# A change to a kernel

A Trainium2 kernel in Tile. Each change is traced through the code before it is run; then its result is given, and at the end why.

## The inputs

From the reference program:

~~~python
D_MODEL = 1024
BATCH = 1
SEQ = 1024
DEPTH = 2
N_A_LAYERS = DEPTH // 2
N_B_LAYERS = DEPTH - N_A_LAYERS
D_FF = 4 * D_MODEL
A_HEADS = 4
A_QK_DIM = D_MODEL // (2 * A_HEADS)
A_V_DIM = D_MODEL // A_HEADS
A_CHUNK = 64
A_Q_COLS = A_HEADS * A_QK_DIM
A_V_COLS = A_HEADS * A_V_DIM
A_IN_COLS = 2 * A_Q_COLS + 2 * A_V_COLS + 2 * A_HEADS
B_HEADS = 8
B_HEAD_DIM = D_MODEL // (2 * B_HEADS)
B_V_DIM = 2 * B_HEAD_DIM
B_Q_COLS = B_HEADS * 2 * B_HEAD_DIM
B_K_COLS = B_HEADS * 2 * B_HEAD_DIM
B_KV_COLS = B_K_COLS + B_HEADS * B_V_DIM
Q_BLOCK = 128
ROPE_THETA = 500000.0
ROPE_DIM = B_HEAD_DIM // 4
NORM_EPS = 1e-6
SUBLN_EPS = 1e-5
kernel_name = "yoco_mlstm_diffattn_hybrid"
~~~

The reference program's inputs, by name, type and shape:

~~~text
x: float32 [1, 1024, 1024]
c: float32 [1, 1024]
positions: int32 [1, 1024]
ada_w: float32 [2, 1024, 6144]
ada_b: float32 [2, 6144]
norm_mix_g: float32 [2, 1024]
norm_mlp_g: float32 [2, 1024]
mlp_w_up: float32 [2, 1024, 4096]
mlp_w_down: float32 [2, 4096, 1024]
mlstm_w_in: float32 [1, 1024, 3080]
mlstm_b_gates: float32 [1, 2, 4]
mlstm_head_g: float32 [1, 1024]
mlstm_w_out: float32 [1, 1024, 1024]
kv_norm_g: float32 [1024]
kv_ada_w: float32 [1024, 2048]
kv_ada_b: float32 [2048]
kv_w: float32 [1024, 2048]
diff_w_q: float32 [1, 1024, 1024]
diff_lambda: float32 [1, 4, 64]
diff_subln_g: float32 [1, 128]
diff_w_out: float32 [1, 1024, 1024]
final_norm_g: float32 [1024]
~~~

## The kernel

This version passes the check below. Parts that the changes do not touch are left out, as marked.

~~~python
import math
from contextlib import ExitStack
import concourse.bass as bass
import concourse.tile as tile
from concourse import mybir
from concourse._compat import with_exitstack
F32 = mybir.dt.float32
F32R = mybir.dt.float32r
I32 = mybir.dt.int32
AF = mybir.ActivationFunctionType
ALU = mybir.AluOpType
AX = mybir.AxisListType
PSUM = bass.MemoryType.PSUM
DRAM = bass.MemoryType.DRAM
P = 128
T = 1024
D = 1024
NB = D // P
HT = 512
# ... lines 20 to 22 left out
BH, BD, BV = 8, 64, 128
FFG = (6, 6, 5, 5, 5, 5)
LN_EXP = "natural_log_exp_and_others"
NG = 2 * AH
EPS = 1e-6
SUB_EPS = 1e-5
LAM_INIT = 0.8 - 0.6 * math.exp(-0.3 * (2 - 1))
BIG = 1e30
V_ADAB, V_KVB, V_NMIX, V_NMLP, V_KVN, V_FIN, V_HEAD, V_SUB, V_FREQ = 0, 96, 112, 128, 144, 152, 160, 168, 169
# ... lines 32 to 38 stand in the diff
    cp = ctx.enter_context(tc.tile_pool(name="cp", bufs=1))
    rawp = ctx.enter_context(tc.tile_pool(name="rawp", bufs=3))
    wp = ctx.enter_context(tc.tile_pool(name="wp", bufs=3))
    dr = ctx.enter_context(tc.tile_pool(name="dr", bufs=1, space=DRAM))
    pools = {}
    def gps():
        return pools["g"].tile([P, HT], F32, tag="g", name="gps")
    def nps():
        return pools["n"].tile([P, HT], F32, tag="n", name="nps")
    def ctile(shape, name, dt=F32):
# ... lines 49 to 62 stand in the diff
    epsc = ctile([P, 1], "epsc")
    dve.memset(epsc, EPS)
    yh = ctile([P, 2, NB, HT], "yh", F32R)
    yl = ctile([P, 2, NB, HT], "yl", F32R)
# ... lines 67 to 73 stand in the diff
    kdr = dr.tile([2, 2 * BH, BD, T], F32, tag="kdr", name="kdr")
    qdr = dr.tile([2 * BH, 2, BD, T], F32, tag="qdr", name="qdr")
    vdr = dr.tile([2, BH, P, NC, BV], F32, tag="vdr", name="vdr")
    def silu(dst, src, tmp):
        act.activation(tmp, src, AF.Sigmoid)
        dve.tensor_tensor(out=dst, in0=src, in1=tmp, op=ALU.mult)
    stmp = rawp.tile([P, D], F32, tag="raw", name="stmp")
# ... lines 81 to 90 stand in the diff
        ang = rp.tile([P, w], F32, tag="ang", name="ang")
        cos = rp.tile([P, w], F32, tag="cos", name="cos")
        sin = rp.tile([P, w], F32, tag="sin", name="sin")
        dve.tensor_copy(out=ang, in_=pi)
        dve.tensor_scalar(out=ang, in0=ang, scalar1=vc[:, V_FREQ:V_FREQ + 1], scalar2=None, op0=ALU.mult)
        MAGIC = 12582912.0
        dve.tensor_scalar(out=cos, in0=ang, scalar1=float(1.0 / (2 * math.pi)), scalar2=None, op0=ALU.mult)
        dve.tensor_scalar(out=cos, in0=cos, scalar1=MAGIC, scalar2=None, op0=ALU.add)
# ... lines 99 to 102 left out
        for cc in (c1, c2, c3):
            dve.scalar_tensor_tensor(ang, cos, -cc, ang, ALU.mult, ALU.add)
        lim = 3.1415925
        dve.tensor_scalar(out=ang, in0=ang, scalar1=lim, scalar2=-lim, op0=ALU.min, op1=ALU.max)
        act.activation(sin, ang, AF.Sin)
        dve.scalar_tensor_tensor(ang, ang, -1.0, ang, ALU.mult, ALU.max)
        dve.tensor_scalar(out=ang, in0=ang, scalar1=-1.0, scalar2=math.pi / 2, op0=ALU.mult, op1=ALU.add)
        last = act.activation(cos, ang, AF.Sin)
        for j, t in enumerate((cos, sin)):
# ... lines 112 to 125 stand in the diff
        for _ in range(k):
            if pend:
                n = pend.pop(0)
                ada_tile(n)
                if n % 8 == 7:
                    ada_bias(n)
    def mcol(l, which, nb):
        return mod[:, l * 48 + which * 8 + nb:l * 48 + which * 8 + nb + 1]
    def scale_cols(slot, sc0, g0):
        dve.scalar_tensor_tensor(acol[:, slot, :], mod[:, sc0:sc0 + 8], 1.0, vc[:, g0:g0 + 8], ALU.add, ALU.mult)
    def split(ph, pl, src):
        act.copy(out=ph, in_=src)
        dve.tensor_tensor(out=pl, in0=src, in1=f32(ph), op=ALU.subtract)
    def wload(src, shape, nbg=1):
        r = rawp.tile(shape, F32, tag="raw", name="wraw")
        sp.dma_start(out=r, in_=src)
        h = wp.tile(shape, F32R, tag="wh", name="wh")
        l = wp.tile(shape, F32R, tag="wl", name="wl")
        split(h, l, r)
        bgwork(nbg)
        return h, l
    def mm3(ps, wh, wl, a, b, first, last):
# ... lines 148 to 177 stand in the diff
            half, o = tb // 4, (tb % 4) * P
            for k in range(NB):
                wh, wl = ws[k // 4]
                a, b = yh[:, half, k, o:o + P], yl[:, half, k, o:o + P]
                pe.matmul(ps, lhsT=a, rhs=wh[:, k % 4], start=k == 0, stop=False)
# ... lines 183 to 188 stand in the diff
        else:
# ... lines 190 to 198 stand in the diff
        act.activation(r, ps, AF.Ln, bias=epsc, scale=1.0 / D)
        act.activation(r, r, AF.Exp, scale=-0.5)
        act.activation(q, r, AF.Square)
        dve.tensor_scalar(out=v, in0=ps, scalar1=1.0 / D, scalar2=EPS, op0=ALU.mult, op1=ALU.add)
        dve.scalar_tensor_tensor(v, q, -0.5, v, ALU.mult, ALU.mult)
        dve.scalar_tensor_tensor(r, v, 1.5, r, ALU.add, ALU.mult)
        return r
    def modulate1(np_, xt, rb, half, k, a, b, on_act=False):
        z = np_.tile([P, HT], F32, tag="s", name="z")
        dve.tensor_tensor(out=z, in0=xt[:, half, k], in1=rb, op=ALU.mult)
        act.activation(yh[:, half, k], z, AF.Identity, bias=b, scale=a)
        if on_act:
            act.activation(z, z, AF.Identity, bias=b, scale=a)
        else:
            dve.tensor_scalar(out=z, in0=z, scalar1=a, scalar2=b, op0=ALU.mult, op1=ALU.add)
        dve.tensor_tensor(out=yl[:, half, k], in0=z, in1=f32(yh[:, half, k]), op=ALU.subtract)
    def modulate(np_, xt, rb, half, slot, shift):
        for k in range(NB):
            modulate1(np_, xt, rb, half, k, acol[:, slot, k:k + 1], shift(k))
    def rstd_small(lp2, d1, n):
# ... lines 219 to 221 left out
        act.activation(r, r, AF.Exp, scale=-0.5)
        dve.tensor_tensor(out=w2, in0=r, in1=r, op=ALU.mult)
        dve.scalar_tensor_tensor(w2, w2, -0.5, d1, ALU.mult, ALU.mult)
        dve.scalar_tensor_tensor(r, w2, 1.5, r, ALU.add, ALU.mult)
        return r
    def load_x(xt, src):
        for half in range(2):
            for k in range(0, NB, 4):
                sp.dma_start(out=xt[:, half, k:k + 4], in_=src[:, half, k:k + 4])
# ... lines 231 to 236 stand in the diff
    kT = mp.tile([P, AH, T], F32, tag="kT", name="kT")
# ... lines 238 to 277 stand in the diff
                if nb < AH:
# ... lines 279 to 289 stand in the diff
        def v_out(h):
            off = NG if h == 0 else 0
            def f(tb, ps):
                act.copy(out=va[:, tb, h, 0:DV], in_=ps[:, off:])
                if h == 0:
                    dve.tensor_tensor(out=gt[:, tb], in0=ps[:, 0:NG], in1=bgt, op=ALU.add)
            return f
        token_major(w_v0, DV + NG, v_out(0))
# ... lines 298 to 303 left out
        act.activation(t0, t0, AF.Exp, scale=-1.0)
# ... lines 305 to 330 left out
        lp2 = ph.enter_context(tc.tile_pool(name="lp2", bufs=2))
        ps = pm.tile([P, HT], F32, tag="mb", name="mps")
        for j, (sel, src) in enumerate(((C_TRI, lf), (C_LO, lf), (C_HI, lf), (C_LAST, m))):
# ... lines 334 to 345 left out
        act.activation(em, m, AF.Exp, scale=-1.0)
        def recurrence(h):
            C = None
            for half in range(2):
# ... lines 350 to 357 left out
                qs = lp2.tile([P, 4, P], F32, tag="qs", name="qs")
# ... lines 359 to 372 left out
                kw = lp2.tile([P, 4, P], F32, tag="kw", name="kw")
# ... lines 374 to 398 left out
                dve.scalar_tensor_tensor(d1, d1, EPS, d1, ALU.mult, ALU.mult)
                dve.scalar_tensor_tensor(d1, ss, 1.0 / DV, d1, ALU.mult, ALU.add)
                dve.tensor_scalar(out=d1, in0=d1, scalar1=1e-37, scalar2=None, op0=ALU.max)
                r = rstd_small(lp2, d1, 4)
                dve.tensor_tensor(out=va[:, chs, h, 0:DV], in0=va[:, chs, h, 0:DV],
# ... lines 404 to 410 stand in the diff
            recurrence(h)
            if h + 1 < AH:
                token_major(w_v[h], DV, v_out(h + 1))
        gemm([w_o[n] for n in range(8)], NB, yhk, ylk, o_out)
    mps.close()
    def residual(np_, xt, gcol, norm):
        def f(g, half, pss):
            for i, ps in enumerate(pss):
                nb = g + i
                dve.scalar_tensor_tensor(xt[:, half, nb], ps, gcol(nb), xt[:, half, nb], ALU.mult, ALU.add)
# ... lines 421 to 431 stand in the diff
            hl = hp.tile([P, 2, max(FFG), HT], F32R, tag="hl", name="hl")
            f0, d0 = 0, 0
            for gi, n in enumerate(FFG):
                def up_out(g, half, pss):
                    for i, ps in enumerate(pss):
                        j = g + i
                        r = np_.tile([P, HT], F32, tag="s", name="r")
                        act.activation(r, ps, AF.Relu)
                        act.activation(hh[:, half, j], r, AF.Square)
# ... lines 441 to 446 stand in the diff
                    d0 += P * P * n
                last = gi == len(FFG) - 1
# ... lines 449 to 455 stand in the diff
        np_ = ph.enter_context(tc.tile_pool(name="np" + name, bufs=4))
        pools["g"] = ph.enter_context(tc.tile_pool(name="pg" + name, bufs=4, space=PSUM))
        pools["n"] = ph.enter_context(tc.tile_pool(name="pn" + name, bufs=3, space=PSUM))
# ... lines 459 to 488 stand in the diff
        return
    rps = ExitStack()
    scr = rps.enter_context(tc.tile_pool(name="scr", bufs=2, side="right"))
    cos = scr.tile([P, T], F32, tag="cos", name="cos", bufs=1)
    sin = scr.tile([P, T], F32, tag="sin", name="sin", bufs=1)
    for j, t in enumerate((cos, sin)):
        sp.dma_start(out=t, in_=tdr[j].partition_broadcast(16))
    def rope_out(dst, scale):
        def f(g, half, pss):
            tsl = slice(half * HT, half * HT + HT)
            def store(nb, src, sc):
                h = scr.tile([P, HT], F32R, tag="sh", name="sh")
                l = scr.tile([P, HT], F32R, tag="sl", name="sl")
                if sc != 1.0:
                    act.mul(out=h, in_=src, mul=sc)
                    dve.scalar_tensor_tensor(l, src, sc, f32(h), ALU.mult, ALU.subtract)
                else:
                    split(h, l, src)
                for s, t in ((0, h), (1, l)):
                    sp.dma_start(out=dst(s)[:, nb * 8:nb * 8 + 8, tsl], in_=f32(t))
            if g == 0:
                a, b = pss
                r1 = scr.tile([P, HT], F32, tag="r1", name="r1", bufs=1)
                r2 = scr.tile([P, HT], F32, tag="r2", name="r2", bufs=1)
                t = scr.tile([P, HT], F32, tag="t", name="t", bufs=1)
                dve.tensor_tensor(out=r1, in0=a, in1=cos[:, tsl], op=ALU.mult)
                dve.tensor_tensor(out=t, in0=b, in1=sin[:, tsl], op=ALU.mult)
                dve.tensor_tensor(out=r1, in0=r1, in1=t, op=ALU.subtract)
                dve.tensor_tensor(out=r2, in0=b, in1=cos[:, tsl], op=ALU.mult)
                dve.tensor_tensor(out=t, in0=a, in1=sin[:, tsl], op=ALU.mult)
                dve.tensor_tensor(out=r2, in0=r2, in1=t, op=ALU.add)
                store(0, r1, scale)
                store(1, r2, scale)
            else:
                for i, ps in enumerate(pss):
                    store(g + i, ps, scale)
        return f
    def v_store(cc):
        def f(tb, ps):
            h = scr.tile([P, 2, BV], F32R, tag="sh", name="vh")
            l = scr.tile([P, 2, BV], F32R, tag="sl", name="vl")
            split(h, l, ps.rearrange("p (h v) -> p h v", h=2))
            for s, t in ((0, h), (1, l)):
                for j in range(2):
# ... lines 533 to 551 stand in the diff
    gsub = ctile([P, 1], "gsub")
    with ExitStack() as ph:
        lamp = ph.enter_context(tc.tile_pool(name="lamp", bufs=1))
        lpt = lamp.tile([P, 4, BD], F32, tag="lpt", name="lpt")
        sp.dma_start(out=lpt, in_=lp.partition_broadcast(P))
        lam = lamp.tile([P, 2], F32, tag="lam", name="lam")
        for j in range(2):
            dve.tensor_tensor_reduce(lpt[:, 2 * j], lpt[:, 2 * j], lpt[:, 2 * j + 1], 1.0, 0.0, ALU.mult, ALU.add,
                                     lam[:, j:j + 1])
        act.activation(lam, lam, AF.Exp)
# ... lines 562 to 570 stand in the diff
                a = kp.tile([P, kl], F32R, tag=f"ka{f}", name="ka")
                b = kp.tile([P, kl], F32R, tag=f"kb{f}", name="kb")
                q = kp.tile([P, HT], F32R, tag=f"q{f}", name="q")
                sp.dma_start(out=f32(q), in_=qdr[g, :, :, half * HT:half * HT + HT].rearrange("s d t -> (s d) t"))
                for s, t in ((0, a), (1, b)):
                    for dup in range(2):
                        sp.dma_start(out=f32(t[dup * BD:dup * BD + BD]), in_=kdr[s, g, :, 0:kl])
                ka.append(a)
                kb.append(b)
                qs.append(q)
            vh = kp.tile([P, kl // P, BV], F32R, tag="vh", name="vh", bufs=1)
# ... lines 582 to 629 stand in the diff
            act.activation(sq, ops, AF.Square)
            ps = pt.tile([P, HT], F32, tag="tp", name="sps", bufs=2)
            for qb in range(4):
                pe.matmul(ps[:, qb * 2:qb * 2 + 2], lhsT=sq[:, qb * P:qb * P + P], rhs=one[:, 0:2],
                          start=True, stop=True)
            v = ap_.tile([P, 4], F32, tag="v", name="v")
            dve.scalar_tensor_tensor(v, ls[:, 0], SUB_EPS, ls[:, 0], ALU.mult, ALU.mult)
            dve.scalar_tensor_tensor(v, ps[:, 0:8].rearrange("p (q w) -> p q w", w=2)[:, :, 0], 1.0 / BV, v,
                                     ALU.mult, ALU.add)
            r = rstd_small(ap_, v, 4)
            ps = pt.tile([P, HT], F32, tag="tp", name="rps", bufs=2)
            for qb in range(4):
# ... lines 642 to 647 stand in the diff
            ap_ = ph.enter_context(tc.tile_pool(name=f"ap{half}", bufs=2))
# ... lines 649 to 657 stand in the diff
                    for i, ps in enumerate(pss):
                        nb = g + i
                        s = ap_.tile([P, HT], F32, tag="xs", name="xs")
                        sp.dma_start(out=s, in_=xdr[:, hf, nb])
                        dve.scalar_tensor_tensor(s, ps, mcol(1, 2, nb), s, ALU.mult, ALU.add)
                        sp.dma_start(out=xdr[:, hf, nb], in_=s)
                        if nb == 0:
                            act.activation(acc[hf], s, AF.Square)
                        else:
# ... lines 667 to 687 stand in the diff
    f = np.float32
    o = {}
    def cont(v):
        return np.ascontiguousarray(v)
    def station(w):
        n = w.shape[1] // P
        return cont(w.reshape(NB, P, n, P).transpose(2, 1, 0, 3))
    def moving(w, cols):
        n = w.shape[1] // cols
        return cont(w.reshape(2, 4, P, n, cols).transpose(3, 0, 2, 1, 4))
    def col(v):
# ... lines 699 to 705 stand in the diff
    cst = np.zeros((P, 8, P), f)
    cst[:, C_ID] = np.eye(P)
    cst[:, C_TRI] = np.where((s >= 64) & (s <= t), 1.0, 0.0) - np.where((s < 64) & (t < s), 1.0, 0.0)
    cst[:, C_LO] = s < 64
    cst[:, C_HI] = s >= 64
    cst[:, C_LAST] = s == P - 1
    cst[:, C_ONE] = 1.0
    cst[:, C_CAUS] = np.where(s <= t, 0.0, BIG)
    cst[:, C_NEG] = np.where(t <= s, 0.0, -BIG)
    o["cst"] = cst
    freq = np.power(f(500000.0), -np.arange(0, 16, 2, dtype=f) / f(16), dtype=f)
    freq[6:] = np.nextafter(freq[6:], f(0))
    vec = [col(a["ada_b"].reshape(-1)), col(a["kv_ada_b"]), col(a["norm_mix_g"].reshape(-1)),
           col(a["norm_mlp_g"].reshape(-1)), col(a["kv_norm_g"]), col(a["final_norm_g"]),
           col(a["mlstm_head_g"][0]), col(a["diff_subln_g"][0]), freq[i // 16][:, None]]
    o["vec"] = cont(np.concatenate(vec, axis=1))
# ... lines 722 to 729 stand in the diff
    o["w_v"] = moving(w[:, 1280:2048], DV)
    o["w_o"] = station(w[:, 2048:3072])
    o["w_mo"] = station(a["mlstm_w_out"][0])
    def rotated(w):
        return w.reshape(D, 2 * BH, 8, 8).transpose(0, 2, 1, 3).reshape(D, D)
    kw = a["kv_w"]
    o["w_kv"] = station(rotated(kw[:, 0:1024]))
    o["w_vb"] = moving(kw[:, 1024:], 256)
    o["w_q"] = station(rotated(a["diff_w_q"][0]))
    o["w_do"] = station(a["diff_w_out"][0])
    o["w_up"] = np.stack([station(a["mlp_w_up"][l]) for l in range(2)])
    dn = []
    for l in range(2):
        r, parts = 0, []
        for n in FFG:
            g = a["mlp_w_down"][l][r * P:(r + n) * P].reshape(n, P, NB, P).transpose(2, 1, 0, 3)
            parts.append(g.reshape(-1))
            r += n
# ... lines 748 to 754 stand in the diff
    import numpy as np
    import concourse.bacc as _bacc
    from concourse.bass_utils import run_bass_kernel_spmd as _run
    laid = _layout(inputs)
    nc = _bacc.Bacc("TRN2", target_bir_lowering=False, num_devices=1)
    arrays, args = {}, []
    for name in _INS:
        v = np.ascontiguousarray(laid[name])
        arrays[f"in_{name}_dram"] = v
        args.append(nc.dram_tensor(f"in_{name}_dram", v.shape, mybir.dt.from_np(v.dtype), kind="ExternalInput").ap())
    args.append(nc.dram_tensor("out_0_dram", _OUT, F32, kind="ExternalOutput").ap())
# ... lines 766 to 770 left out
~~~

## The check

Each version is built for the chip and then run in the instruction-level simulator with its race detector on. The run must end, and the outputs must be finite and agree with the reference within bounds. A version can fail by a data race, a semaphore race, a deadlock, NaN or inf, wrong values, a read of memory that it has not written, or a refusal by the build. The simulator fills memory that was never written with NaN and refuses most reads of bytes that still belong to an earlier tile. Tile gives a tile its slot at its first write; tiles of one tag take their slots in the order in which the code first writes them, while other ready work may be reordered; a deadlock over slots is found when the kernel is built. The race detector takes semaphore waits and drains, with what follows from them, as order. Queue order serves between TensorE's matmuls and transposes, except in the row-tile case below; on another engine it does not order a compute instruction's write after an earlier compute instruction's read, whatever the distance. It also counts as data races, when nothing orders them, two engines on one PSUM bank and 32-partition quadrant, reads included; two matmuls from different row tiles of one tiling mode into one bank and quadrant; and two Pool instructions in which different Q7 cores both read or both write the same 16 partitions, the cores being counted from each operand's start partition. A wait on an engine's compute instruction covers its earlier compute instructions. Most reads of SBUF or PSUM bytes last written under another tensor's name are refused, padding included.

## Change 1, to the kernel above

~~~diff
--- before.py
+++ after.py
@@ -32,7 +32,7 @@
 NVEC = 170
 C_ID, C_TRI, C_LO, C_HI, C_LAST, C_ONE, C_CAUS, C_NEG = range(8)
 @with_exitstack
-def tile_yoco(ctx: ExitStack, tc: tile.TileContext, x, c, ccol, pos, cst, vec, bg, lp, ada, ada_s,
+def tile_yoco(ctx: ExitStack, tc: tile.TileContext, x, c, pos, cst, vec, bg, lp, ada,
               w_in, w_v0, w_v, w_o, w_mo, w_kv, w_vb, w_q, w_do, w_up, w_dn, out, stop=None):
     nc = tc.nc
     pe, act, dve, sp = nc.tensor, nc.scalar, nc.vector, nc.sync
@@ -49,14 +49,11 @@
         return cp.tile(shape, dt, tag=name, name=name)
     def f32(ap):
         return ap.bitcast(F32)
-    cc_ = ctile([P, NB], "ccol")
-    sp.dma_start(out=cc_, in_=ccol)
     sil = ctile([P, D], "sil")
     sp.dma_start(out=sil, in_=c.partition_broadcast(P))
     vc = ctile([P, NVEC], "vc")
     sp.dma_start(out=vc, in_=vec)
     cs = ctile([P, 8, P], "cs")
-    sp.dma_start(out=cs, in_=cst)
     ident, one = cs[:, C_ID], cs[:, C_ONE]
     identr = ctile([P, P], "identr", F32R)
     negr = ctile([P, P], "negr", F32R)
@@ -67,7 +64,6 @@
     acc = [ctile([P, HT], f"acc{h}") for h in range(2)]
     mod = ctile([P, 112], "mod")
     acol = ctile([P, 5, NB], "acol")
-    sc2 = ctile([P, NB, 2], "sc2")
     tdr = dr.tile([2, 8, T], F32, tag="tdr", name="tdr")
     osig = dr.tile([NB, P, 2, HT], F32, tag="osig", name="osig")
     xdr = dr.tile([P, 2, NB, HT], F32, tag="xdr", name="xdr")
@@ -81,10 +77,6 @@
     silu(sil, sil, stmp)
     with ExitStack() as ph:
         rp = ph.enter_context(tc.tile_pool(name="rp", bufs=1))
-        ct = rp.tile([P, NB], F32, tag="ct", name="ct")
-        silu(cc_, cc_, ct)
-        for j in range(2):
-            dve.tensor_copy(out=sc2[:, :, j], in_=cc_)
         w = T // 16
         pi = rp.tile([P, w], I32, tag="pi", name="pi")
         sp.dma_start(out=pi, in_=pos.rearrange("(c t) -> c t", t=w).partition_broadcast(8))
@@ -112,14 +104,12 @@
             sp.dma_start(out=tdr[j].rearrange("f (c t) -> (f c) t", t=w), in_=t)
     with tc.issue_after(last.ins):
         act.preload_act_table_set(LN_EXP)
-    act.copy(out=identr, in_=ident)
-    act.copy(out=negr, in_=cs[:, C_NEG])
     def ada_bias(n):
         dve.tensor_tensor(out=mod[:, n - 7:n + 1], in0=mod[:, n - 7:n + 1],
                           in1=vc[:, V_ADAB + n - 7:V_ADAB + n + 1], op=ALU.add)
     def ada_tile(n):
         r = rawp.tile([P, D], F32, tag="raw", name="adar")
-        sp.dma_start(out=r, in_=ada[n - 4])
+        sp.dma_start(out=r, in_=ada[n])
         dve.tensor_tensor_reduce(r, r, sil, 1.0, 0.0, ALU.mult, ALU.add, mod[:, n:n + 1])
     pend = [n for n in range(16, 48)] + [n for n in range(96, 112)] + [n for n in range(48, 96)]
     def bgwork(k=1):
@@ -148,30 +138,35 @@
         pe.matmul(ps, lhsT=wh, rhs=a, start=first, stop=False)
         pe.matmul(ps, lhsT=wh, rhs=b, start=False, stop=False)
         pe.matmul(ps, lhsT=wl, rhs=a, start=False, stop=last)
-    def gemm(srcs, nk, ah, al, consume, nbg=1, halves=(0, 1), width=2, merged=False):
-        for g in range(0, len(srcs), width):
-            n = min(width, len(srcs) - g)
-            ws = [wload(srcs[g + i], [P, nk, P], nbg) for i in range(n)]
-            if merged and g == 0:
-                pss = {h: [gps() for _ in range(n)] for h in halves}
+    def gemm_steps(srcs, nk, ah, al, consume, nbg=1, halves=(0, 1), width=2, merged=False, hooks=None, pre=None):
+        groups = [list(range(g, min(g + width, len(srcs)))) for g in range(0, len(srcs), width)]
+        def load(g):
+            return [wload(srcs[i], [P, nk, P], nbg) for i in g]
+        nxt = pre or load(groups[0])
+        for gi, g in enumerate(groups):
+            ws, n = nxt, len(g)
+            if hooks and gi in hooks:
+                hooks[gi]()
+            passes = [halves] if merged and gi == 0 else [(h,) for h in halves]
+            for pi, hs in enumerate(passes):
+                pss = {h: [gps() for _ in range(n)] for h in hs}
                 for k in range(nk):
-                    for h in halves:
+                    for h in hs:
                         for i in range(n):
                             mm3(pss[h][i], ws[i][0][:, k], ws[i][1][:, k], ah(h, k), al(h, k), k == 0, k == nk - 1)
-                for h in halves:
-                    consume(g, h, pss[h])
-                continue
-            for h in halves:
-                pss = [gps() for _ in range(n)]
-                for k in range(nk):
-                    for i in range(n):
-                        mm3(pss[i], ws[i][0][:, k], ws[i][1][:, k], ah(h, k), al(h, k), k == 0, k == nk - 1)
-                consume(g, h, pss)
+                    if k == 0 and pi == 0 and gi + 1 < len(groups):
+                        nxt = load(groups[gi + 1])
+                    yield
+                for h in hs:
+                    consume(g[0], h, pss[h])
+    def gemm(*args, **kw):
+        for _ in gemm_steps(*args, **kw):
+            pass
     def yhk(half, k):
         return yh[:, half, k]
     def ylk(half, k):
         return yl[:, half, k]
-    def token_major(src, w, consume, nbg=1):
+    def token_major(src, w, consume, nbg=1, hook=None):
         ws = [wload(src[j], [P, 4, w], nbg) for j in range(2)]
         for tb in range(NC):
             ps = gps()[:, :w]
@@ -183,6 +178,8 @@
                 pe.matmul(ps, lhsT=a, rhs=wl[:, k % 4], start=False, stop=False)
                 pe.matmul(ps, lhsT=b, rhs=wh[:, k % 4], start=False, stop=k == NB - 1)
             consume(tb, ps)
+            if tb == 3 and hook:
+                hook()
     def sumsq(np_, src, half, first):
         if first:
             act.activation(acc[half], src, AF.Square)
@@ -190,9 +187,10 @@
             s = np_.tile([P, HT], F32, tag="s", name="sq")
             act.activation(s, src, AF.Square)
             dve.tensor_tensor(out=acc[half], in0=acc[half], in1=s, op=ALU.add)
-    def rstd_of(np_, half):
-        ps = nps()
-        pe.matmul(ps, lhsT=one, rhs=acc[half], start=True, stop=True)
+    def rstd_of(np_, half, ps=None):
+        if ps is None:
+            ps = nps()
+            pe.matmul(ps, lhsT=one, rhs=acc[half], start=True, stop=True)
         v = np_.tile([P, HT], F32, tag="s", name="nv")
         q = np_.tile([P, HT], F32, tag="s", name="nq")
         r = np_.tile([P, HT], F32, tag=f"rb{half}", name="rb", bufs=1)
@@ -231,6 +229,46 @@
     def finish(xt):
         for half in range(2):
             sp.dma_start(out=out[:, half], in_=xt[:, half])
+    start = ExitStack()
+    xp = start.enter_context(tc.tile_pool(name="xp", bufs=1, side="right"))
+    np_ = start.enter_context(tc.tile_pool(name="np0", bufs=4, side="right"))
+    pools["g"] = start.enter_context(tc.tile_pool(name="pg0", bufs=4, space=PSUM))
+    pools["n"] = start.enter_context(tc.tile_pool(name="pn0", bufs=2, space=PSUM))
+    xt = xp.tile([P, 2, NB, HT], F32, tag="x", name="x")
+    with ExitStack() as ph:
+        ap0 = ph.enter_context(tc.tile_pool(name="ap0", bufs=8))
+        def ada_pair(k):
+            for n in (k, 8 + k):
+                r = ap0.tile([P, D], F32, tag="r", name="adar")
+                sp.dma_start(out=r, in_=ada[n])
+                dve.tensor_tensor_reduce(r, r, sil, 1.0, 0.0, ALU.mult, ALU.add, mod[:, n:n + 1])
+            dve.tensor_tensor(out=mod[:, k:k + 9:8], in0=mod[:, k:k + 9:8],
+                              in1=vc[:, V_ADAB + k:V_ADAB + k + 9:8], op=ALU.add)
+            dve.scalar_tensor_tensor(acol[:, 0, k:k + 1], mod[:, 8 + k:9 + k], 1.0, vc[:, V_NMIX + k:V_NMIX + k + 1],
+                                     ALU.add, ALU.mult)
+        def norm0(half):
+            ps = nps()
+            for k in range(NB):
+                q = np_.tile([P, HT], F32, tag="s", name="sq")
+                act.activation(q, xt[:, half, k], AF.Square)
+                pe.matmul(ps, lhsT=one, rhs=q, start=k == 0, stop=k == NB - 1)
+            return rstd_of(np_, half, ps)
+        for k in range(3):
+            ada_pair(k)
+        for k in range(0, NB, 4):
+            sp.dma_start(out=xt[:, 0, k:k + 4], in_=x[:, 0, k:k + 4])
+        sp.dma_start(out=cs, in_=cst)
+        pre = [wload(w_in[n], [P, NB, P], 0) for n in range(2)]
+        for k in range(0, NB, 4):
+            sp.dma_start(out=xt[:, 1, k:k + 4], in_=x[:, 1, k:k + 4])
+        act.copy(out=identr, in_=ident)
+        act.copy(out=negr, in_=cs[:, C_NEG])
+        rbs = [norm0(0), norm0(1)]
+        for k in range(NB):
+            if k >= 3:
+                ada_pair(k)
+            for half in range(2):
+                modulate1(np_, xt, rbs[half], half, k, acol[:, 0, k:k + 1], mod[:, k:k + 1], True)
     mps = ExitStack()
     mp = mps.enter_context(tc.tile_pool(name="mp", bufs=1))
     qT = mp.tile([P, AH, T], F32, tag="qT", name="qT")
@@ -238,40 +276,7 @@
     gt = mp.tile([P, NC, NG], F32, tag="gt", name="gt")
     bgt = mp.tile([P, NG], F32, tag="bgt", name="bgt")
     sp.dma_start(out=bgt, in_=bg.partition_broadcast(P))
-    with ExitStack() as ph1:
-        xp = ph1.enter_context(tc.tile_pool(name="xp", bufs=1, side="right"))
-        np_ = ph1.enter_context(tc.tile_pool(name="np0", bufs=4, side="right"))
-        pools["g"] = ph1.enter_context(tc.tile_pool(name="pg0", bufs=4, space=PSUM))
-        pools["n"] = ph1.enter_context(tc.tile_pool(name="pn0", bufs=2, space=PSUM))
-        xt = xp.tile([P, 2, NB, HT], F32, tag="x", name="x")
-        load_x(xt, x)
-        rbs = []
-        for half in range(2):
-            for k in range(NB):
-                sumsq(np_, xt[:, half, k], half, k == 0)
-            rbs.append(rstd_of(np_, half))
-        for k in range(NB):
-            if k % 2 == 0:
-                r = rawp.tile([P, NB, P], F32, tag="raw", name="adas")
-                sp.dma_start(out=r, in_=ada_s[k // 2])
-                ps = nps()
-                for j in range(NB):
-                    pe.matmul(ps[:, 0:2], lhsT=r[:, j], rhs=sc2[:, j], start=j == 0, stop=j == NB - 1)
-                dve.tensor_tensor(out=mod[:, k:k + 1], in0=ps[:, 0:1], in1=vc[:, V_ADAB + k:V_ADAB + k + 1], op=ALU.add)
-            else:
-                r = rawp.tile([P, D], F32, tag="raw", name="adar")
-                sp.dma_start(out=r, in_=ada[k // 2])
-                dve.tensor_tensor_reduce(r, r, sil, 1.0, 0.0, ALU.mult, ALU.add, mod[:, k:k + 1])
-                dve.tensor_tensor(out=mod[:, k:k + 1], in0=mod[:, k:k + 1], in1=vc[:, V_ADAB + k:V_ADAB + k + 1],
-                                  op=ALU.add)
-            r = rawp.tile([P, D], F32, tag="raw", name="adar")
-            sp.dma_start(out=r, in_=ada[4 + k])
-            dve.tensor_tensor_reduce(r, r, sil, 1.0, 0.0, ALU.mult, ALU.add, mod[:, 8 + k:9 + k])
-            a = acol[:, 0, k:k + 1]
-            dve.tensor_tensor(out=a, in0=mod[:, 8 + k:9 + k], in1=vc[:, V_ADAB + 8 + k:V_ADAB + 9 + k], op=ALU.add)
-            dve.scalar_tensor_tensor(a, a, 1.0, vc[:, V_NMIX + k:V_NMIX + k + 1], ALU.add, ALU.mult)
-            for half in range(2):
-                modulate1(np_, xt, rbs[half], half, k, a, mod[:, k:k + 1], True)
+    with start:
         def qk_out(g, half, pss):
             for i, ps in enumerate(pss):
                 nb = g + i
@@ -279,11 +284,13 @@
                     act.copy(out=qT[:, nb, half * HT:half * HT + HT], in_=ps)
                 else:
                     act.mul(out=kT[:, nb - AH, half * HT:half * HT + HT], in_=ps, mul=float(DK ** -0.5))
-        gemm([w_in[n] for n in range(8)], NB, yhk, ylk, qk_out, merged=True)
+        gemm([w_in[n] for n in range(8)], NB, yhk, ylk, qk_out, merged=True, pre=pre)
+        bgwork(2)
     vps = ExitStack()
     vp = vps.enter_context(tc.tile_pool(name="vp", bufs=1, side="right"))
     va = vp.tile([P, NC, AH, VW], F32, tag="va", name="va")
     dve.memset(va[:, :, :, DV:], 1.0)
+    gp = vps.enter_context(tc.tile_pool(name="gp", bufs=3, side="right"))
     with ExitStack() as ph:
         pools["g"] = ph.enter_context(tc.tile_pool(name="pg1", bufs=3, space=PSUM))
         pm = ph.enter_context(tc.tile_pool(name="pm", bufs=1, space=PSUM))
@@ -404,7 +411,7 @@
                                   in1=r.unsqueeze(2).to_broadcast([P, 4, DV]), op=ALU.mult)
         def o_out(g, half, pss):
             for i, ps in enumerate(pss):
-                s = lp2.tile([P, HT], F32, tag="os", name="os", bufs=3)
+                s = lp2.tile([P, HT], F32, tag="os", name="os")
                 act.copy(out=s, in_=ps)
                 sp.dma_start(out=osig[g + i, :, half], in_=s)
         for h in range(AH):
@@ -421,11 +428,13 @@
                 if norm:
                     sumsq(np_, xt[:, half, nb], half, nb == 0)
         return f
-    def mlp(np_, l, xt, slot, nbg):
-        scale_cols(slot, l * 48 + 32, V_NMLP + 8 * l)
-        for half in range(2):
+    def mlp_norm(np_, l, xt, slot, half=0):
+        def f():
             rb = rstd_of(np_, half)
             modulate(np_, xt, rb, half, slot, lambda k: mcol(l, 3, k))
+        return f
+    def mlp(np_, l, xt, slot, nbg, hook, before=None):
+        mlp_norm(np_, l, xt, slot, 1)()
         with ExitStack() as ph:
             hp = ph.enter_context(tc.tile_pool(name=f"hp{l}", bufs=1))
             hh = hp.tile([P, 2, max(FFG), HT], F32R, tag="hh", name="hh")
@@ -441,6 +450,8 @@
                         dve.tensor_tensor(out=r, in0=r, in1=r, op=ALU.mult)
                         dve.tensor_tensor(out=hl[:, half, j], in0=r, in1=f32(hh[:, half, j]), op=ALU.subtract)
                 gemm([w_up[l, f0 + j] for j in range(n)], NB, yhk, ylk, up_out, nbg if gi else 2 * nbg)
+                if gi == len(FFG) - 1 and before:
+                    before()
                 srcs = []
                 for nb in range(NB):
                     srcs.append(w_dn[l, d0:d0 + P * P * n].rearrange("(p k c) -> p k c", p=P, k=n))
@@ -449,7 +460,7 @@
                 res = residual(np_, xt, lambda nb: mcol(l, 5, nb), last)
                 for halves in (((0,), (1,)) if last else ((0, 1),)):
                     gemm(srcs, n, lambda half, k: hh[:, half, k], lambda half, k: hl[:, half, k], res,
-                         0 if last else nbg, halves)
+                         0 if last else nbg, halves, hooks={2: hook} if hook and halves == (1,) else None)
                 f0 += n
     def resident(ph, name):
         xp = ph.enter_context(tc.tile_pool(name="xp" + name, bufs=1))
@@ -459,30 +470,45 @@
         return xp.tile([P, 2, NB, HT], F32, tag="x", name="x"), np_
     l0 = ExitStack()
     xt, np_ = resident(l0, "1")
-    load_x(xt, x)
-    with ExitStack() as ph:
-        gp = ph.enter_context(tc.tile_pool(name="gp", bufs=3))
-        for half in range(2):
-            for vb in range(NB):
-                og = gp.tile([P, HT], F32, tag="og", name="og")
-                sp.dma_start(out=og, in_=osig[vb, :, half])
-                last = act.activation(og, og, AF.Sigmoid)
-                ps = nps()
-                h, v0 = vb // 2, (vb % 2) * P
-                for q in range(4):
-                    pe.transpose(ps[:, q * P:(q + 1) * P], va[:, half * 4 + q, h, v0:v0 + P], ident)
-                dve.scalar_tensor_tensor(og, ps, vc[:, V_HEAD + vb:V_HEAD + vb + 1], og, ALU.mult, ALU.mult)
-                split(yh[:, half, vb], yl[:, half, vb], og)
-            if half == 1:
+    def gated(half):
+        for vb in range(NB):
+            og = gp.tile([P, HT], F32, tag="og", name="og")
+            sp.dma_start(out=og, in_=osig[vb, :, half])
+            last = act.activation(og, og, AF.Sigmoid)
+            ps = nps()
+            h, v0 = vb // 2, (vb % 2) * P
+            for q in range(4):
+                pe.transpose(ps[:, q * P:(q + 1) * P], va[:, half * 4 + q, h, v0:v0 + P], ident)
+            dve.scalar_tensor_tensor(og, ps, vc[:, V_HEAD + vb:V_HEAD + vb + 1], og, ALU.mult, ALU.mult)
+            split(yh[:, half, vb], yl[:, half, vb], og)
+            if half == 1 and vb == NB - 1:
                 with tc.issue_after(last.ins):
                     act.preload_act_table_set(LN_EXP)
-            gemm([w_mo[n] for n in range(8)], NB, yhk, ylk, residual(np_, xt, lambda nb: mcol(0, 2, nb), True), 0, (half,))
+    def project0(half, hooks):
+        gemm([w_mo[n] for n in range(8)], NB, yhk, ylk, residual(np_, xt, lambda nb: mcol(0, 2, nb), True), 0, (half,),
+             hooks=hooks)
+    gated(0)
+    load_x(xt, x)
+    project0(0, {1: lambda: gated(1)})
+    if stop != 1:
+        scale_cols(1, 32, V_NMLP)
+        norm1 = mlp_norm(np_, 0, xt, 1)
+    project0(1, {2: norm1} if stop != 1 else None)
     vps.close()
     if stop == 1:
         finish(xt)
         l0.close()
         return
-    mlp(np_, 0, xt, 1, 1)
+    kvn = {}
+    def kv_norm(half):
+        def f():
+            kvn[half] = rstd_of(np_, half)
+            modulate(np_, xt, kvn[half], half, 2, lambda k: mod[:, 96 + k:97 + k])
+            sp.dma_start(out=xdr[:, half], in_=xt[:, half])
+        return f
+    if stop != 2:
+        l0hook = kv_norm(0)
+    mlp(np_, 0, xt, 1, 1, l0hook if stop != 2 else None, lambda: scale_cols(2, 104, V_KVN))
     if stop == 2:
         finish(xt)
         l0.close()
@@ -533,19 +559,14 @@
                     sp.dma_start(out=vdr[s, 2 * cc + j, :, tb], in_=f32(t[:, j]))
         return f
     q_out = rope_out(lambda s: qdr[:, s], float(BD ** -0.5))
-    scale_cols(2, 104, V_KVN)
     scale_cols(3, 48 + 8, V_NMIX + 8)
-    rbs = []
-    for half in range(2):
-        rbs.append(rstd_of(np_, half))
-        modulate(np_, xt, rbs[half], half, 2, lambda k: mod[:, 96 + k:97 + k])
-    for half in range(2):
-        sp.dma_start(out=xdr[:, half], in_=xt[:, half])
+    kv_norm(1)()
     gemm([w_kv[n] for n in range(8)], NB, yhk, ylk, rope_out(lambda s: kdr[s], 1.0))
+    def q_norm(half):
+        modulate(np_, xt, kvn[half], half, 3, lambda k: mcol(1, 0, k))
     for cc in range(4):
-        token_major(w_vb[cc], 256, v_store(cc))
-    for half in range(2):
-        modulate(np_, xt, rbs[half], half, 3, lambda k: mcol(1, 0, k))
+        token_major(w_vb[cc], 256, v_store(cc), hook=(lambda: q_norm(0)) if cc == 3 else None)
+    q_norm(1)
     gemm([w_q[n] for n in range(8)], NB, yhk, ylk, q_out, 1, (0,))
     l0.close()
     nlam = ctile([P, 1], "nlam")
@@ -562,9 +583,10 @@
         dve.tensor_tensor(out=nlam, in0=lam[:, 1:2], in1=lam[:, 0:1], op=ALU.subtract)
         dve.tensor_scalar(out=nlam, in0=nlam, scalar1=-LAM_INIT, scalar2=None, op0=ALU.add)
         dve.tensor_scalar(out=gsub, in0=vc[:, V_SUB:V_SUB + 1], scalar1=1.0 - LAM_INIT, scalar2=None, op0=ALU.mult)
-    def attention(half, kp, ap_, psc, pt):
+    def attention(half, kp, ap_, psc, pt, filler, rate):
         kl = HT * (half + 1)
-        for h in range(BH):
+        heads, units = {}, {}
+        def load(h):
             ka, kb, qs = [], [], []
             for f in range(2):
                 g = 2 * h + f
@@ -582,48 +604,59 @@
             vl = kp.tile([P, kl // P, BV], F32R, tag="vl", name="vl", bufs=1)
             sp.dma_start(out=f32(vh), in_=vdr[0, h, :, 0:kl // P])
             sp.dma_start(out=f32(vl), in_=vdr[1, h, :, 0:kl // P])
-            ops = pt.tile([P, HT], F32, tag="av", name="ops", bufs=1)
-            ls = ap_.tile([P, 2, 4], F32, tag="ls", name="ls")
-            for pr in range(2):
+            heads[h] = dict(ka=ka, kb=kb, qs=qs, vh=vh, vl=vl)
+        def scores(h, qb):
+            H = heads[h]
+            n = half * 4 + qb + 1
+            if qb == 0:
+                H["ls"] = ap_.tile([P, 2, 4], F32, tag="ls", name="ls")
+            ls, pp = H["ls"], []
+            for f in range(2):
+                ps = psc.tile([P, kl], F32, tag="sc", name="sc")
+                lq = H["qs"][f][:, qb * P:qb * P + P]
+                for k0 in range(0, n * P, HT):
+                    k1 = min(n * P, k0 + HT)
+                    last = k1 == n * P
+                    pe.matmul(ps[:, k0:k1], lhsT=lq, rhs=H["ka"][f][:, k0:k1], start=True, stop=False)
+                    pe.matmul(ps[:, k0:k1], lhsT=lq, rhs=H["kb"][f][:, k0:k1], start=False, stop=not last)
+                pe.matmul(ps[:, n * P - P:n * P], lhsT=identr, rhs=negr, start=False, stop=True)
+                mx = ap_.tile([P, 1], F32, tag="mx", name="mx", bufs=4)
+                dve.tensor_reduce(out=mx, in_=ps[:, 0:n * P], axis=AX.X, op=ALU.max, negate=True)
+                pf = ap_.tile([P, kl], F32, tag=f"p{f}", name="pf")
+                act.activation(pf[:, 0:n * P], ps[:, 0:n * P], AF.Exp, bias=mx, accum_out=ls[:, f, qb:qb + 1])
+                pp.append(pf)
+            units[h, qb] = pp
+        def combine(h, qb):
+            H = heads[h]
+            n, pr, qi = half * 4 + qb + 1, qb // 2, qb % 2
+            if qi == 0:
                 nk = half * 4 + pr * 2 + 2
-                ath = ap_.tile([P, nk, 256], F32R, tag="ath", name="ath", bufs=1)
-                atl = ap_.tile([P, nk, 256], F32R, tag="atl", name="atl", bufs=1)
-                for qi in range(2):
-                    qb = pr * 2 + qi
-                    n = half * 4 + qb + 1
-                    pp = []
-                    for f in range(2):
-                        ps = psc.tile([P, kl], F32, tag="sc", name="sc")
-                        lq = qs[f][:, qb * P:qb * P + P]
-                        for k0 in range(0, n * P, HT):
-                            k1 = min(n * P, k0 + HT)
-                            last = k1 == n * P
-                            pe.matmul(ps[:, k0:k1], lhsT=lq, rhs=ka[f][:, k0:k1], start=True, stop=False)
-                            pe.matmul(ps[:, k0:k1], lhsT=lq, rhs=kb[f][:, k0:k1], start=False, stop=not last)
-                        pe.matmul(ps[:, n * P - P:n * P], lhsT=identr, rhs=negr, start=False, stop=True)
-                        mx = ap_.tile([P, 1], F32, tag="mx", name="mx", bufs=4)
-                        dve.tensor_reduce(out=mx, in_=ps[:, 0:n * P], axis=AX.X, op=ALU.max, negate=True)
-                        pf = ap_.tile([P, kl], F32, tag=f"p{f}", name="pf")
-                        act.activation(pf[:, 0:n * P], ps[:, 0:n * P], AF.Exp, bias=mx,
-                                       accum_out=ls[:, f, qb:qb + 1])
-                        pp.append(pf)
-                    cc = ap_.tile([P, 1], F32, tag="cc", name="cc", bufs=4)
-                    dve.reciprocal(cc, ls[:, 1, qb:qb + 1])
-                    dve.scalar_tensor_tensor(cc, ls[:, 0, qb:qb + 1], nlam, cc, ALU.mult, ALU.mult)
-                    dve.scalar_tensor_tensor(pp[0][:, 0:n * P], pp[1][:, 0:n * P], cc, pp[0][:, 0:n * P],
-                                             ALU.mult, ALU.add)
-                    for k0 in range(0, n, 4):
-                        k1 = min(n, k0 + 4)
-                        ps = pt.tile([P, 4, P], F32, tag="tp", name="tps", bufs=2)
-                        for k in range(k0, k1):
-                            pe.transpose(ps[:, k - k0], pp[0][:, k * P:k * P + P], ident)
-                        split(ath[:, k0:k1, qi * P:qi * P + P], atl[:, k0:k1, qi * P:qi * P + P], ps[:, 0:k1 - k0])
-                for k in range(nk):
-                    c0 = 128 if k == nk - 1 else 0
-                    o = ops[:, pr * 256 + c0:pr * 256 + 256]
-                    pe.matmul(o, lhsT=vh[:, k], rhs=ath[:, k, c0:], start=k == 0, stop=False)
-                    pe.matmul(o, lhsT=vl[:, k], rhs=ath[:, k, c0:], start=False, stop=False)
-                    pe.matmul(o, lhsT=vh[:, k], rhs=atl[:, k, c0:], start=False, stop=k == nk - 1)
+                H["ath"] = ap_.tile([P, nk, 256], F32R, tag="ath", name="ath", bufs=1)
+                H["atl"] = ap_.tile([P, nk, 256], F32R, tag="atl", name="atl", bufs=1)
+            p0, p1 = units.pop((h, qb))
+            ls, ath, atl = H["ls"], H["ath"], H["atl"]
+            cc = ap_.tile([P, 1], F32, tag="cc", name="cc", bufs=4)
+            dve.reciprocal(cc, ls[:, 1, qb:qb + 1])
+            dve.scalar_tensor_tensor(cc, ls[:, 0, qb:qb + 1], nlam, cc, ALU.mult, ALU.mult)
+            dve.scalar_tensor_tensor(p0[:, 0:n * P], p1[:, 0:n * P], cc, p0[:, 0:n * P], ALU.mult, ALU.add)
+            for k0 in range(0, n, 4):
+                k1 = min(n, k0 + 4)
+                ps = pt.tile([P, 4, P], F32, tag="tp", name="tps", bufs=2)
+                for k in range(k0, k1):
+                    pe.transpose(ps[:, k - k0], p0[:, k * P:k * P + P], ident)
+                split(ath[:, k0:k1, qi * P:qi * P + P], atl[:, k0:k1, qi * P:qi * P + P], ps[:, 0:k1 - k0])
+        def values(h, pr):
+            H = heads[h]
+            nk = half * 4 + pr * 2 + 2
+            if pr == 0:
+                H["o"] = pt.tile([P, HT], F32, tag="av", name="ops", bufs=1)
+            for k in range(nk):
+                c0 = 128 if k == nk - 1 else 0
+                o = H["o"][:, pr * 256 + c0:pr * 256 + 256]
+                mm3(o, H["vh"][:, k], H["vl"][:, k], H["ath"][:, k, c0:], H["atl"][:, k, c0:], k == 0, k == nk - 1)
+        def subnorm(h):
+            H = heads[h]
+            ops, ls = H["o"], H["ls"]
             o32 = ap_.tile([P, HT], F32, tag="o32", name="o32", bufs=1)
             act.copy(out=o32, in_=ops)
             sq = ap_.tile([P, HT], F32, tag="sq", name="sq", bufs=1)
@@ -642,6 +675,23 @@
                 pe.transpose(ps[:, qb * P:qb * P + P], r[:, qb:qb + 1].to_broadcast([P, P]), ident)
             dve.scalar_tensor_tensor(o32, o32, gsub, ps, ALU.mult, ALU.mult)
             split(yh[:, half, h], yl[:, half, h], o32)
+        seq = [(h, qb) for h in range(BH) for qb in range(4)]
+        load(0)
+        scores(0, 0)
+        for i, (h, qb) in enumerate(seq):
+            if qb == 1 and h + 1 < BH:
+                load(h + 1)
+            if i + 1 < len(seq):
+                scores(*seq[i + 1])
+            combine(h, qb)
+            if qb % 2:
+                values(h, qb // 2)
+            if qb == 3:
+                subnorm(h)
+            for _ in range(rate):
+                next(filler, None)
+        for _ in filler:
+            pass
     for half in range(2):
         with ExitStack() as ph:
             kp = ph.enter_context(tc.tile_pool(name=f"kp{half}", bufs=2))
@@ -649,9 +699,8 @@
             psc = ph.enter_context(tc.tile_pool(name=f"psc{half}", bufs=3 - half, space=PSUM))
             pt = ph.enter_context(tc.tile_pool(name=f"pt{half}", bufs=1, space=PSUM))
             pools["g"] = ph.enter_context(tc.tile_pool(name=f"pf{half}", bufs=2 - half, space=PSUM))
-            attention(half, kp, ap_, psc, pt)
             if half == 0:
-                gemm([w_q[n] for n in range(8)], NB, yhk, ylk, q_out, 1, (1,))
+                attention(0, kp, ap_, psc, pt, gemm_steps([w_q[n] for n in range(8)], NB, yhk, ylk, q_out, 1, (1,)), 1)
                 rps.close()
             else:
                 def stream(g, hf, pss):
@@ -667,21 +716,25 @@
                             sq = ap_.tile([P, HT], F32, tag="sq", name="sq", bufs=1)
                             act.activation(sq, s, AF.Square)
                             dve.tensor_tensor(out=acc[hf], in0=acc[hf], in1=sq, op=ALU.add)
-                gemm([w_do[n] for n in range(8)], NB, yhk, ylk, stream, 1, (0,), 1)
+                attention(1, kp, ap_, psc, pt,
+                          gemm_steps([w_do[n] for n in range(8)], NB, yhk, ylk, stream, 1, (0,), 1), 2)
     with ExitStack() as ph:
         xt, np_ = resident(ph, "2")
         load_x(xt, xdr)
-        gemm([w_do[n] for n in range(8)], NB, yhk, ylk, residual(np_, xt, lambda nb: mcol(1, 2, nb), True), 0, (1,))
+        scale_cols(4, 48 + 32, V_NMLP + 8)
+        gemm([w_do[n] for n in range(8)], NB, yhk, ylk, residual(np_, xt, lambda nb: mcol(1, 2, nb), True), 0, (1,),
+             hooks={1: mlp_norm(np_, 1, xt, 4)} if stop != 3 else None)
         if stop == 3:
             finish(xt)
             return
-        mlp(np_, 1, xt, 4, 0)
-        for half in range(2):
+        def final(half):
             rb = rstd_of(np_, half)
             for k in range(NB):
                 dve.scalar_tensor_tensor(xt[:, half, k], xt[:, half, k], vc[:, V_FIN + k:V_FIN + k + 1], rb,
                                          ALU.mult, ALU.mult)
                 sp.dma_start(out=out[:, half, k], in_=xt[:, half, k])
+        mlp(np_, 1, xt, 4, 0, lambda: final(0))
+        final(1)
 def _layout(inputs):
     import numpy as np
     a = {k: np.asarray(v) for k, v in inputs.items()}
@@ -699,7 +752,6 @@
         return v.reshape(-1, P).T
     o["x"] = cont(a["x"][0].reshape(2, HT, NB, P).transpose(3, 0, 2, 1))
     o["c"] = cont(a["c"][0])
-    o["ccol"] = cont(a["c"][0].reshape(NB, P).T)
     o["pos"] = cont(a["positions"][0])
     i = np.arange(P)
     s, t = i[:, None], i[None, :]
@@ -722,8 +774,7 @@
     o["bg"] = cont(a["mlstm_b_gates"][0].reshape(-1))
     o["lp"] = cont(a["diff_lambda"][0])
     aw = np.concatenate([a["ada_w"][0].T, a["ada_w"][1].T, a["kv_ada_w"].T], axis=0).reshape(112, P, D)
-    o["ada"] = cont(np.concatenate([aw[1:8:2], aw[8:]], axis=0))
-    o["ada_s"] = cont(station(a["ada_w"][0][:, 0:1024])[0::2])
+    o["ada"] = cont(aw)
     w = a["mlstm_w_in"][0]
     o["w_in"] = station(w[:, 0:1024])
     o["w_v0"] = moving(np.concatenate([w[:, 3072:3080], w[:, 1024:1280]], axis=1), DV + NG)[0]
@@ -748,7 +799,7 @@
         dn.append(np.concatenate(parts))
     o["w_dn"] = np.stack(dn)
     return o
-_INS = ["x", "c", "ccol", "pos", "cst", "vec", "bg", "lp", "ada", "ada_s", "w_in", "w_v0", "w_v", "w_o", "w_mo", "w_kv", "w_vb",
+_INS = ["x", "c", "pos", "cst", "vec", "bg", "lp", "ada", "w_in", "w_v0", "w_v", "w_o", "w_mo", "w_kv", "w_vb",
         "w_q", "w_do", "w_up", "w_dn"]
 _OUT = (P, 2, NB, HT)
 def kernel(**inputs):
~~~

### Trace

1. Hunks in order.
- Signature and `_INS`: `ccol` and `ada_s` go.
- Start: `cc_`, `sc2` and `ct` go; the load of `cs` and the copies into `identr`, `negr` move down; `ada[n - 4]` becomes `ada[n]`.
- `gemm` becomes the generator `gemm_steps`, with `hooks`, `pre` and a prefetch of the next group (tags raw, wh, wl, g).
- `token_major` gets `hook`; `rstd_of` gets `ps`.
- New start block: xp, np0 on the right, pg0 with 4 banks, pn0 with 2, ap0 with 8 slots.
- `gp` moves into `vps`; `os` drops to 2 slots.
- `mlp` is split into `mlp_norm` and hooks; `gated`, `project0`, `kv_norm`, `q_norm` are new.
- `attention` is cut into load, scores, combine, values, subnorm plus a filler.
- `final(0)` moves into a hook; `_layout` gives `ada` as `aw`.

2. Names and layout. The arguments run x, c, pos, cst, vec, bg, lp, ada, w_in and on; `_INS` has the same order. Old `ada` for n = 16 took index 12, which was 4 odd rows plus `aw[8:]`, hence aw[16]; the new `ada[16]` is the same row. Columns 0 to 15 come from `ada_pair`, n = k and 8 + k. The call site is left out.

3. Is `cs` read before its load? `ident` and `one` are only views. The DMA `sp.dma_start(out=cs, in_=cst)` stands before both copies and before `norm0`, the first printed matmul on `one`. Lines 99 to 102 are left out, but belong to the angle reduction. Closed by that DMA.

4. `ada_pair`. For k = 0, `mod[:, 0:9:8]` names columns 0 and 8; for k = 7, `7:16:8` names 7 and 15, both just written by the reduce. The bias columns are the same offsets, as V_ADAB is 0. `acol[:, 0, k]` is (mod[8+k] + 1) times the norm gain, as before. The modulate loop runs `ada_pair(k)` for k ≥ 3 before use, and k = 0 to 2 ran above.

5. `norm0`. Eight squares go through tag s (4 slots), each read by one matmul into one bank, start at k = 0, stop at k = 7. No other group opens in that bank. `rstd_of(np_, half, ps)` skips its own matmul. `acc` is not read here, and later `sumsq` begins with `nb == 0`, which overwrites. Banks: 4 + 2 = 6 of 8.

6. Does the prefetch deadlock over slots? Group 0 holds wh0, wh1 of three slots; `nxt = load(groups[1])` after k = 0 asks for wh2 and wh3. wh3 waits until wh0 is released, which needs the remaining matmuls and nothing from wh3. Those need g tiles: the merged first pass takes four at once, a plain pass two, and each `consume` frees them without weights. In raw, wraw3 may sit on one of three slots while its split waits; background tiles cycle through the other two. With nbg = 2 the order is wraw2, a, a, wraw3, a, a, and no `a` needs wraw3 freed. The consume work may be scheduled ahead of the stalled copy, since other ready work can be reordered. No cycle is found. For the last group `gi + 1 < len(groups)` is false and nothing stays over.

7. Are `mod` columns ready when read earlier? `pend` is 16..47, 96..111, 48..95. The q/k gemm gives 6, as `pre` used 0, and `bgwork(2)` makes 8. `w_v0` gives 2, three `token_major` calls 6, `w_o` 8: total 24, so 16..39 with bias at 39. `scale_cols(1, 32, ...)` reads 32..39 and `norm1` reads 24..31: ready. In mlp 0 the first up gemm gives 12, reaching count 36, so 40..47 precede the down residual. 8 more make 44, and the next up gemm 6 make 50, so 96..111 are done at 48. `before` runs only at the last group. All 96 are done before `scale_cols(3, ...)`.

8. Start pools. ap0 closes before mp opens on the left, and `with start:` closes only right-side and PSUM pools. Start total: cp about 80,140 B, rawp 3 × 4,224, wp 6 × 4,224, xp 32,768, np0 12,288, ap0 32,768, about 196,000 B against about 212,800. That fits.

9. Recurrence space: `gp` adds 6,144 B, `os` gives back 2,048 and the removed columns about 100. The other tiles of that phase are left out, so the total cannot be formed. Growth is about 4,000 B, a remaining risk.

10. `gated` and `project0`. `gated(1)` at group 1 of half 0 writes `yh[:, 1]`, while the gemm reads half 0. `va` and `gp` are read before `vps.close()`. `norm1` at group 2 of half 1 needs acc[0] and xt half 0, both finished by `project0(0)`, and overwrites `yh[:, 0]`, whose readers are all traced earlier. Tile orders these as write after read.

11. `kv_norm(0)` runs in the last down gemm for half 1, which reads hh and hl, not yh. xt half 0 was finished by the (0,) pass, and `scale_cols(2, ...)` by `before`. Its rb0 must live until `q_norm(0)`; between them only `kv_norm(1)` makes an rb tile, tag rb1, so nothing takes rb0. `q_norm(0)` comes after tb == 3 of cc = 3; tb 4 to 7 read half 1 only. Sound.

12. Attention slots. First trip: load(0), scores(0,0), scores(0,1), combine(0,0). At qb = 1, load(1) asks for vh with one slot while head 0 still needs it for `values(0,0)` and `values(0,1)`. That DMA waits for those reads, which depend on nothing of head 1; ka, kb and q have two slots. p0 and p1 have two slots each: unit i + 1 is written before combine i, unit i + 2 after it. ath has one: combine(0,2) follows values(0,0), combine(1,0) follows values(0,3//2). ls has two, for h and h + 1. av has one: subnorm(h) precedes values(h+1, 0). Last trip i = 31 makes no further scores. The stalled DMA is no cycle.

13. Arithmetic of `values`: `mm3` gives vh·ath, vh·atl, vl·ath, the former three terms. At k = nk - 1, c0 = 128 avoids the unwritten corner of ath. The pr = 1 start clears bits of a bank whose pr = 0 group is complete; the Trainium skill's PSUM page says only bits are cleared, not data, so it keeps its sums.

14. Fillers. Half 0: 4 groups × 8 = 32 yields against 32 steps; the final loop runs the last consume. It reads `yh[:, 1]` while subnorm writes `yh[:, 0]`, and writes qdr columns of half 1 while loads read half 0. Half 1: 64 yields at 2 per step, reading `yh[:, 0]` while half 1 is written. Banks: 3 + 3 + 2 = 8, then 4 + 3 + 1 = 8. Filler sums have their own banks.

15. Tail. `mlp_norm(np_, 1, xt, 4)` at group 1 needs acc[0] from `stream`, drained before, and xt from `load_x(xt, xdr)`. `final(0)` touches xt half 0 after its residual; the running pass writes half 1.

16. No fault is found. The riskiest access is the vh prefetch in a single slot, closed because `values(h, 1)`, for which it waits, depends on nothing of head h + 1; the unseen space of step 9 and the wh3 wait remain. The forecast is a pass.

Verdict before the run: it passes the check (chance of passing: 83 in 100).

### Result

The version passed the check.

## Why change 1 passed

A near version read memory that it had not written, or went out of bounds:

~~~text
RuntimeError: Attempt to read data for sbuf tensor mod_79 (id: 16) accessed memory that's partially uninitialized
~~~

From that version to this one:

~~~diff
--- before.py
+++ after.py
@@ -286,4 +286,5 @@
                     act.mul(out=kT[:, nb - AH, half * HT:half * HT + HT], in_=ps, mul=float(DK ** -0.5))
         gemm([w_in[n] for n in range(8)], NB, yhk, ylk, qk_out, merged=True, pre=pre)
+        bgwork(2)
     vps = ExitStack()
     vp = vps.enter_context(tc.tile_pool(name="vp", bufs=1, side="right"))
~~~

The easiest thing to break is the supply of `mod` columns, because background work is counted by `wload` calls. `scale_cols(1, 32, V_NMLP)` reads `mod[:, 32:40]`. `pend` starts at column 16 and `ada_bias` runs only when `n % 8 == 7`, so columns 16 to 39 need 24 tiles.

The q/k `gemm` used to give 8. With `pre` loaded at nbg 0 it gives 6. `w_v0` adds 2, the three calls on `w_v[h]` add 6 and `w_o` adds 8; the `w_mo` gemms pass 0. That is 22: columns 16 to 37, with 38 and 39 unwritten and no bias on 32 to 39. `bgwork(2)` brings it back to 24.

The near version lacks only that line. Its message names `mod` as partially uninitialized, which fits the read by `scale_cols`; that this is the failing instruction is likely, since the message names no instruction. The old kernel reached 24 through 8 + 2 + 6 + 8. The rule comes from the code's counts and the message: bytes must be written before they are read.

On a chip. No chip run of this version is shown, and a pass in the simulator leaves that open.

The trace in hindsight. Step 7 decided it: its count of 6 + 2 + 2 + 6 + 8 = 24, with the bias at 39, holds on a recount and is exactly what the near version lacks. Step 16 ranks the `vh` prefetch as riskiest; the near run shows a failure at the background count instead, which step 7 had closed. The pass settles the space doubt of step 9 and the `wh3` slot wait of steps 6 and 16 for this build. Steps 2, 3 and 9 rested partly on left-out lines: the call site, the angle lines and the recurrence tiles.

To carry over. When a change moves weight loads out of a loop that also drives counted background work, recount that work up to each reader of its results, including the last column and the bias trigger.
